# A change to a kernel

A Trainium2 kernel in raw Bass. Each change is traced through the code before it is run; then its result is given, and at the end why.

## The inputs

From the reference program:

~~~python
D_MODEL = 1024
BATCH = 1
SEQ = 1024
DEPTH = 1
DEC_BATCH = 8
DEC_SEQ = 4
PAST_LEN = 512
PAGE_SIZE = 128
CONV_W = D_MODEL // 4
POOL_W = D_MODEL // 4
N_HEADS = 8
HEAD_DIM = (D_MODEL - CONV_W - POOL_W) // N_HEADS
NSA_W = N_HEADS * HEAD_DIM
KV_HEADS = 2
GQA_GROUP = N_HEADS // KV_HEADS
KV_W = KV_HEADS * HEAD_DIM
CONV_WIDTH = 31
CONV_BUF = CONV_WIDTH - 1
POOL_WINDOWS = (2, 4, 8, 16)
POOL_GROUP_W = POOL_W // len(POOL_WINDOWS)
POOL_BUF = max(POOL_WINDOWS) - 1
CMP_STRIDE = 16
CMP_BLOCK = 2 * CMP_STRIDE
SLC_BLOCK = 64
SLC_TOPK = 16
WINDOW = 512
Q_BLOCK = 128
NUM_BUCKETS = 32
MAX_DISTANCE = 128
D_FF = -(-(8 * D_MODEL) // (3 * 256)) * 256
EPS = 1e-6
NEG = -1e30
FORCE = 1e4
OFF_POOL = 2 * CONV_W
OFF_Q = OFF_POOL + POOL_W
OFF_KV = OFF_Q + NSA_W
OFF_GATE = OFF_KV + 6 * KV_W
IN_W = OFF_GATE + 3 * N_HEADS
kernel_name = 'hybrid_conv_pool_nsa_decoder_step'
~~~

The reference program's inputs, by name, type and shape:

~~~text
x_prompt: float32 [1, 1024, 1024]
x_sample: float32 [8, 4, 1024]
cache_cmp_kv: float32 [1, 40, 128, 2, 2, 64]
cache_slc_kv: float32 [1, 40, 128, 2, 2, 64]
cache_win_kv: float32 [1, 8, 512, 2, 2, 64]
state_conv: float32 [1, 8, 30, 256]
state_pool: float32 [1, 8, 15, 256]
page_table: int32 [8, 4]
rel_bias: float32 [32, 8]
norm1: float32 [1, 1024]
w_in: float32 [1, 1024, 2072]
conv_dw: float32 [1, 31, 256]
conv_b: float32 [1, 256]
conv_ln_g: float32 [1, 256]
conv_ln_b: float32 [1, 256]
pool_w: float32 [1, 4, 64, 64]
pool_scale: float32 [1, 256]
cmp_pe_k: float32 [1, 32, 64]
cmp_wk: float32 [1, 32, 64, 64]
cmp_pe_v: float32 [1, 32, 64]
cmp_wv: float32 [1, 32, 64, 64]
w_out: float32 [1, 1024, 1024]
norm2: float32 [1, 1024]
w_gu: float32 [1, 1024, 5632]
w_down: float32 [1, 2816, 1024]
final_norm: float32 [1024]
~~~

## The kernel

This version passes the check below. Parts that the changes do not touch are left out, as marked.

~~~python
import math
from contextlib import ExitStack
import numpy as np
import concourse.bass as bass
from concourse import mybir
F32 = mybir.dt.float32
F32R = mybir.dt.float32r
I32 = mybir.dt.int32
ALU = mybir.AluOpType
ACT = mybir.ActivationFunctionType
AX = mybir.AxisListType.X
P = 128
D = 1024
T = 1024
NB, NS = 8, 4
TS = NB * NS
TT = T + TS
NT = T // P
KD = D // P
PAST, PAGE = 512, 128
NPG = PAST // PAGE
CONV_W, POOL_W, NH, HD, KVH = 256, 256, 8, 64, 2
GQ = NH // KVH
CW, CB = 31, 30
PB = 15
# ... lines 26 to 30 left out
KF = DFF // P
EPS, NEG = 1e-6, -1e30
OFF_POOL, OFF_Q = 2 * CONV_W, 2 * CONV_W + POOL_W
OFF_KV = OFF_Q + NH * HD
KVC = 6 * KVH * HD
KVG = KVC + 3 * NH
IN_W = OFF_KV + KVG
NCH = TT // 3
GE, UE = CB + NS, PB + NS
# ... lines 40 to 42 left out
FT = 2
NF = KF // FT
NLOOP = (NF - 3) // 2
WB = KD
WGU, WDN = 2 * FT, KD
# ... lines 48 to 50 left out
C_ID, C_OH, C_MN, C_MW, C_MC = 0, 128, 416, 480, 484
C_GM, C_VA, C_IW, C_FX, C_SEL, C_END = 612, 636, 637, 639, 669, 925
CMPN = 15
KC_L = NB * PAST + TT
KC_N = KC_L // STRIDE - 1
# ... lines 56 to 100 left out
def tile_rows(i):
    return P if i < NT else TS
SJOBS = [(G, br) for G in range(2) for br in range(3)]
NSJ = len(SJOBS)
# ... lines 105 to 108 left out
    cols = [(c, min(P, w - c)) for c in range(0, w, P)]
    return [cols[k:k + 4] for k in range(0, len(cols), 4)]
BOTH = 2
ORDER = [(0, 1), (0, 2), (BOTH, 0), (1, 1), (1, 2)]
# ... lines 113 to 138 left out
JOBS = [x for _, _, jobs, _ in steps() for x in jobs]
JOB = {x: k for k, x in enumerate(JOBS)}
NJ = len(JOBS)
LASTJOB = {n: k for k, (n, _) in enumerate(JOBS)}
def score_places():
    places, last, at = [], [0] * 4, 0
# ... lines 145 to 157 left out
U_Q, U_K, U_V, U_G = 6, 10, 14, 16
# ... lines 159 to 166 left out
            keys += [("P", j, k) for k in range(len(s_groups(j)))]
# ... lines 168 to 194 left out
def build(nc, A, out):
    ctx = ExitStack()
    with ctx:
        def sem(name):
            return ctx.enter_context(nc.semaphore(name))
        def at(name, shape, offset, dt=F32):
            return nc.alloc_sbuf_tensor_at(name, shape, dt, offset=offset)
# ... lines 202 to 205 left out
        bank = [t[:, 512 * k:512 * k + 512] for t in (psA, psB, psC, psD) for k in range(2)]
        scores = [psA, psB]
        cpk = at("cpk", [P, C_END], 16512)
        avg = at("avg", [P, P], 20224)
        featT = at("featT", [P, KD, TT], 20736)
        gB = at("gB", [P, D], 54528)
        small = at("small", [P, 64], 58624)
        nmax = at("nmax", [P, 4], 58880)
        mhalf, epsc = small[:, 0:1], small[:, 1:2]
        stat, ms, rstd = small[:, 2:11], small[:, 11:20], small[:, 20:29]
# ... lines 216 to 220 left out
        ident = cpk[:, C_ID:C_ID + P]
        M_Q, M_K, M_C, M_Z, M_S, M_L = 58912, 75808, 84256, 92704, 121376, 125952
# ... lines 223 to 303 left out
                wide[:, pj - 2, b, :].rearrange("p (n c) -> p n c", n=NPG)
        fH = at("fH", [P, KD, TT], M_Q, F32R)
        fL = at("fL", [P, KD, TT], M_Z, F32R)
# ... lines 307 to 323 stand in the diff
            "tri_in table_mm table_ev stab_mm stab_ev fvec_ev fvec_out btab_in tsel_done prep "
            "sq_done ms_done rstd_done xn_done turn_x evac_xa evac_xd state_turn state_ev "
            "z_mm zH_done zL_done sig_done glu_done uq_ev kv_ev kvt_mm kvt_a kvt_d perm_done valid_done last_out "
            "dve pool pairsum pool_d conv_done mean_mm yc_done sq2_done var_mm std_done norm_done silu_in lin_done "
# ... lines 328 to 340 stand in the diff
            if key in DRAINED_D:
                eng.wait_ge(s["turn_drain_d"], DRAINED_D[key])
            else:
                eng.wait_ge(s["turn_drain"], DRAINED_A[key])
        def z_order(m):
            return (1, 2, 0) if m == U_V + 1 else (0, 1, 2)
# ... lines 347 to 358 left out
        def ffn_order(eng, gu, dn):
            gu(0, WB)
            gu(1, WB + WGU)
            at = WB + 2 * WGU
            with eng.Fori(0, NLOOP) as t:
                for x in range(2):
                    w = t * (2 * (WGU + WDN)) + (at + (WGU + WDN) * x)
                    dn(t * 2 + x, w)
                    gu(t * 2 + (x + 2), w + WDN)
            f = 2 * NLOOP
            at += f * (WGU + WDN)
            dn(f, at)
            gu(f + 2, at + WDN)
            dn(f + 1, at + WDN + WGU)
            dn(f + 2, at + 2 * WDN + WGU)
        @block.sync
        def _(sp):
            def load_x(dst, i):
                n = tile_rows(i)
                src = A["x_prompt"][0, P * i:P * i + P, :] if i < NT else A["x_sample"].rearrange("b t d -> (b t) d")
                return sp.dma_start(dst[0:n, :], src)
# ... lines 380 to 458 left out
            def load_pages(pj):
# ... lines 460 to 462 left out
                for b in range(4):
# ... lines 464 to 470 left out
                    else:
                        sp.dma_start(slot[:, :, :], A["cache_win_kv"][0, 4 * G + b].rearrange(
# ... lines 473 to 478 left out
            sp.wait_ge(s["score_mm"], NSJ + NJ)
            def raw(w, par):
# ... lines 481 to 492 stand in the diff
                             ).then_inc(s[f"raw_in{m % 2}"], 16)
                for g in range(KVH):
# ... lines 495 to 500 stand in the diff
                for x in range(2 * FT):
                    c = (x % 2) * DFF + P * (x // 2)
                    sp.dma_start(raw(w + x, x % 2), w_gu[:, :, bass.ds(f * (FT * P) + c, P)]).then_inc(s[f"raw_in{x % 2}"], 48)
            def load_dn(f, w):
                for m in range(KD):
# ... lines 506 to 518 stand in the diff
        @block.tensor
        def _(pe):
            def turn_tile(dst, src, n):
                return pe.transpose(dst, src, ident[0:n, 0:n])
            def turn_norm(xs, done, filled, eva, evd, between):
                for i in range(NT + 1):
                    n = tile_rows(i)
                    pe.wait_ge(s[done], i + 1)
                    if i >= 2:
                        pe.wait_ge(s[eva], i - 1)
                        pe.wait_ge(s[evd], i - 1)
                    for k in range(KD):
                        b = bank[4 + 2 * (i % 2) + k // 4]
                        mm = turn_tile(b[:, P * (k % 4):P * (k % 4) + n], xs[i % 2][0:n, P * k:P * k + P], n)
                    mm.then_inc(s[filled], 1)
                    between(i)
            def tables():
# ... lines 536 to 538 left out
                for c in range(CMPN):
                    at = -(CBLK - 1) - STRIDE * (c - 8) - DLO
                    mm = pe.matmul(bank[1][:, NH * c:NH * c + NH], distt[:, at:at + P], rbias, start=True, stop=True)
                mm.then_inc(s["table_mm"], 1)
            def states():
# ... lines 544 to 550 left out
                for c in range(2):
                    mm = turn_tile(bank[7][:, 120 * c:120 * c + 120], stin[0:120, 2, P * c:P * c + P], 120)
                mm.then_inc(s["state_turn"], 1)
# ... lines 554 to 558 left out
            def z_chunk(m, n):
                c0, w = chunks[n]
                if n == 0 and m == U_V + 1:
                    pe.wait_ge(s["std_done"], 1)
                for k in range(KD):
                    for wt, mv in ((zH, xH), (zH, xL), (zL, xH)):
                        mm = pe.matmul(bank[3 * (m % 2) + n][:, 0:w], wt[:, m % 2, k, :], mv[:, k, c0:c0 + w],
# ... lines 566 to 754 left out
            def p_score(n, r):
# ... lines 756 to 761 left out
                else:
# ... lines 763 to 767 left out
                    for c in range(0, w, half_w):
                        cols = slice(k0 + c, k0 + c + half_w)
                        pe.matmul(sc[:, c:c + half_w], qS[:, g, r, :], kH[:, br - 1, g, cols], start=True, stop=False)
                        mm = pe.matmul(sc[:, c:c + half_w], qS[:, g, r, :], kL[:, br - 1, g, cols], start=False, stop=True)
                mm.then_inc(s["score_mm"], 1)
            def p_values(n, x):
# ... lines 774 to 777 left out
                if br == 0:
                    mm = pe.matmul(o, vcBD, pt, start=False, stop=False)
                else:
                    first = x == 0 and (g, br) == ORDER[0]
                    if first and i == 0:
                        pe.wait_ge(s["v_pad"], 4)
                    elif first:
                        pe.wait_ge(s["o_ev"], i)
                    kt = x if br == 1 else i + 1 - g_width(n) // P + x
                    vc = 256 * br + P * g
                    mm = pe.matmul(o, kvtok[:, kt, vc:vc + P], pt, start=first,
                                   stop=((g, br) == ORDER[-1] and x == len(g_tiles(n)) - 1))
                mm.then_inc(s["probT_used"], 1)
# ... lines 791 to 806 left out
            def unit_chunk(par, nk, mH, mL, n, ready):
                at, cw = chunks[n]
                for k in range(nk):
                    ready(n, k)
                    for wt, mv in ((wH, mH), (wH, mL), (wL, mH)):
                        mm = pe.matmul(bank[3 * par + n][:, 0:cw], wt[:, par, k, :], mv[:, k, at:at + cw],
                                       start=(k == 0 and mv is mH and wt is wH), stop=(k == nk - 1 and wt is wL))
                if n == 2:
                    mm.then_inc(s["unit_mm"], 1)
            def unit(w, par, nk, mH, mL, free, ready=lambda n, k: None):
                pe.wait_ge(s["wL_done"], w + 1)
# ... lines 818 to 865 stand in the diff
                last = not isinstance(f, int) or f < NF - 1
                pe.wait_ge(s["aL_done"], (f + 1) * (3 * FT))
                par = dn_par[0] % 2
                dn_par[0] += 1
                for m in range(KD):
                    if m >= 2 or not last:
                        D_ = f * KD + (m - 2)
# ... lines 873 to 889 stand in the diff
                sc_.wait_ge(s[f"z_in{m % 3}"], 32 * (m // 3 + 1))
                if m >= 2:
                    sc_.wait_ge(s["z_mm"], 3 * (m - 1))
                w = P if m < U_G else 3 * NH
                sc_.copy(zH[:, m % 2, :, 0:w], zraw[:, m % 3, :, 0:w]).then_inc(s["zH_done"], 1)
            def evac_x(p):
                n = tile_rows(p)
                sc_.wait_ge(s["turn_x"], p + 1)
                for hf in range(2):
# ... lines 899 to 916 left out
            for m in range(NU):
# ... lines 918 to 920 left out
                for x, n in enumerate(z_order(m)):
                    c0, w = chunks[n]
# ... lines 923 to 936 left out
                    elif m < U_G:
                        if m == U_V and n == 0:
                            sc_.wait_ge(s["fvec_out"], 16)
                        dst = (keysC, keysT, valsT)[(m - U_K) // 2][:, (m - U_K) % 2]
# ... lines 941 to 1054 left out
            def p_exp(n, r):
# ... lines 1056 to 1073 left out
                sc_.activation(prob(n, r)[:, 0:w], p_scores(n, r)[:, 0:w], ACT.Exp,
                               bias=nmax[:, job % 4:job % 4 + 1], scale=-1.0, accum_out=psums[q % 4][:, r:r + 1]).then_inc(s["exp_done"], 1)
            def out_tile(i):
                sc_.wait_ge(s["probT_used"], OUT_AFTER[i] + 1)
                sc_.copy(featT[:, 4:8, P * i:P * i + P], bank[6].rearrange("p (r t) -> p r t", r=GQ)
                         ).then_inc(s["o_ev"], 1)
            def round_w(w, par, nk):
                sc_.wait_ge(s[f"raw_in{par}"], half(w, par) * 48 + 48)
                if not (isinstance(w, int) and w < 2):
                    sc_.wait_ge(s["unit_mm"], w - 1)
                sc_.copy(wH[:, par, 0:nk, :], wraw[:, par, 0:nk, :]).then_inc(s["wH_done"], 1)
            late_exp = []
            for _, _, jobs, tiles in steps():
# ... lines 1087 to 1089 left out
                for n, x in tiles:
# ... lines 1091 to 1098 left out
                    else:
                        nturn[0] += 1
                    for o, last in OUT_AFTER.items():
# ... lines 1102 to 1115 stand in the diff
                    sc_.wait_ge(s["o_ev"], NT)
                sc_.copy(fH[:, k, :], featT[:, k, :]).then_inc(s["mixH_done"], 1)
# ... lines 1118 to 1141 stand in the diff
                for x in range(2 * FT):
# ... lines 1143 to 1154 stand in the diff
                            sc_.copy(aH[:, par, x // 2, at:at + cw], hid[:, n, :]).then_inc(s["aH_done"], 1)
            def dn(f, w):
                for m in range(KD):
                    if m < KD - 1:
                        round_w(w + (m + 1), (m + 1) % 2, FT)
                    elif not isinstance(f, int) or f < NF - 3 + 1:
                        round_w(w + KD, 0, KD)
                    elif f < NF - 1:
# ... lines 1163 to 1171 stand in the diff
            def link(op):
                chain[0] += 1
                op.then_inc(s["dve"], 1)
                dve.wait_ge(s["dve"], chain[0])
            dve.memset(mhalf, -0.5)
            dve.memset(epsc, EPS)
            dve.memset(avg[:, :], 1.0 / CONV_W)
            dve.memset(rbias[32:33, :], 1.0).then_inc(s["prep"], 1)
            def tables():
                dve.wait_ge(s["table_mm"], 1)
                dve.tensor_scalar(fvec, bank[0][0:NH, 0:BAND], -1.0, None, ALU.mult).then_inc(s["fvec_ev"], 1)
# ... lines 1183 to 1194 left out
            def states():
                dve.wait_ge(s["state_turn"], 1)
                for c in range(2):
                    for k in range(2):
                        dst = smp(glu[:, c, :], CB + T, GE, 0, CB)[:, 4 * k:4 * k + 4]
# ... lines 1200 to 1206 left out
            def norm(xs, outs, sq_, ms_, rs_, xn_, filled, evd, gain, base, free, between=lambda i: None, ahead=0):
                for i in range(-ahead, NT + 3):
                    a = i + ahead
                    if a <= NT:
                        dve.wait_ge(s[sq_], base + a + 1)
                        n = tile_rows(a)
                        dve.tensor_scalar(ms[0:n, a:a + 1], stat[0:n, a:a + 1], 1.0 / D, EPS, ALU.mult, ALU.add
                                          ).then_inc(s[ms_], 1)
                    if i < 0:
                        continue
                    n = tile_rows(i)
                    if i >= 2 and filled:
                        p, n1 = i - 2, tile_rows(i - 2)
                        dve.wait_ge(s[filled], p + 1)
                        if callable(evd):
                            evd(p)
                        else:
                            dve.tensor_copy(featT[:, 4:8, P * p:P * p + n1],
                                            bank[5 + 2 * (p % 2)].rearrange("p (k t) -> p k t", k=4)[:, :, 0:n1]
                                            ).then_inc(s[evd], 1)
                    if i <= NT:
                        dve.wait_ge(s[rs_], base + i + 1)
                        if i == 0:
                            dve.wait_ge(s[gain], 16)
                        free(i)
                        dve.scalar_tensor_tensor(out=outs[i % len(outs)][0:n, :], in0=xs(i)[0:n, :], scalar=rstd[0:n, i:i + 1],
                                                 in1=gB[0:n, :], op0=ALU.mult, op1=ALU.mult).then_inc(s[xn_], 1)
                    between(i)
# ... lines 1235 to 1242 left out
            def rest_z(m):
                dve.wait_ge(s["zH_done"], m + 1)
                w = P if m < U_G else 3 * NH
                dve.tensor_tensor(zL[:, m % 2, :, 0:w], zraw[:, m % 3, :, 0:w], zH[:, m % 2, :, 0:w].bitcast(F32), ALU.subtract
                                  ).then_inc(s["zL_done"], 1)
# ... lines 1248 to 1303 left out
            for x, (c, k) in enumerate(taps):
                if x % 6 == 5 and nextz <= U_V:
                    rest_z(nextz)
                    nextz += 1
                    if nextz in (10, 12):
                        pooled(nextz // 2 - 5)
                tap(c, k)
# ... lines 1311 to 1316 stand in the diff
                    y, b, o = ybuf[:, c, c0:c0 + w], bank[(6, 7, 3)[n]][:, 0:w], yc[:, c, c0:c0 + w]
                    if c0 == T:
                        y = smp(ybuf[:, c, :], CB + T, GE, 0, NS)
# ... lines 1320 to 1326 stand in the diff
            for c in range(2):
                dve.tensor_tensor(yc[:, c, :], yc[:, c, :], ystd, ALU.mult).then_inc(s["norm_done"], 1)
            rest_z(U_G)
            for i in range(NT + 1):
                n = tile_rows(i)
                dve.wait_ge(s["kvt_mm"], i + 1)
                dve.tensor_copy(kvtok[0:n, i, 4 * P:KVG], bank[6 + i % 2][0:n, 0:2 * P + 3 * NH]).then_inc(s["kvt_d"], 1)
            for kv, dst in ((0, ckT), (1, cvT)):
# ... lines 1335 to 1444 left out
            def group_weights(n):
# ... lines 1446 to 1448 left out
                dve.wait_ge(s["exp_done"], NSJ + LASTJOB[n] + 1)
                if q >= 4:
                    dve.wait_ge(s["scaled"], GQ * (q - 3))
                dve.reciprocal(rc, psums[q % 4]).then_inc(s["sum_read"], 1)
                dve.wait_ge(s["sum_read"], q + 1)
                c = KVC + NH * br + GQ * g
                dve.tensor_tensor(rc, rc, kvtok[:, i, c:c + GQ], ALU.mult).then_inc(s["rec_done"], 1)
                dve.wait_ge(s["rec_done"], q + 1)
            def weigh_head(n, r):
                p = prob(n, r)[:, 0:g_width(n)]
                dve.tensor_scalar(p, p, precs[DENSE[n] % 4][:, r:r + 1], None, ALU.mult).then_inc(s["scaled"], 1)
# ... lines 1460 to 1464 left out
            def link2(op):
                chain[0] += 1
                op.then_inc(s["dve"], 1)
                dve.wait_ge(s["dve"], chain[0])
            def rest_w(w, par, nk):
                dve.wait_ge(s["wH_done"], w + 1)
                dve.tensor_tensor(wL[:, par, 0:nk, :], wraw[:, par, 0:nk, :], wH[:, par, 0:nk, :].bitcast(F32), ALU.subtract
                                  ).then_inc(s["wL_done"], 1)
            for q, r, jobs, tiles in steps():
# ... lines 1474 to 1483 left out
                if r == 3 and rider(q) is not None:
                    c_scale(rider(q))
                for n, x in tiles:
                    if ("t", n, x) in DRAINED_D:
# ... lines 1488 to 1526 stand in the diff
                for x in range(2 * FT):
# ... lines 1528 to 1539 stand in the diff
                            n = y - 1
                            at, cw = chunks[n]
                            dve.wait_ge(s["aH_done"], F * 3 + (n + 1))
                            dve.tensor_tensor(aL[:, par, x // 2, at:at + cw], hid[:, n, :],
                                              aH[:, par, x // 2, at:at + cw].bitcast(F32), ALU.subtract).then_inc(s["aL_done"], 1)
            def dn(f, w):
                for m in range(KD):
                    if m < KD - 1:
                        rest_w(w + (m + 1), (m + 1) % 2, FT)
                    elif not isinstance(f, int) or f < NF - 3 + 1:
                        rest_w(w + KD, 0, KD)
# ... lines 1551 to 1557 stand in the diff
                        y = yT[:, m, at:at + cw]
# ... lines 1559 to 1569 stand in the diff
            def store(dst, src_):
                nst[0] += 1
                pool.dma_start(dst, src_).then_inc(s["stores"], 16)
# ... lines 1573 to 1577 left out
            def rstds(ms_, rs_, base):
                pool.wait_ge(s["prep"], 1)
                for i in range(NT + 1):
                    n = tile_rows(i)
                    pool.wait_ge(s[ms_], base + i + 1)
                    pool.tensor_tensor(rstd[0:n, i:i + 1], ms[0:n, i:i + 1], mhalf[0:n, :], ALU.pow).then_inc(s[rs_], 1)
# ... lines 1584 to 1595 left out
            pool.dma_start(scratch.ap(), fvec[:, None, :].to_broadcast([NH, P, BAND])).then_inc(s["fvec_out"], 16)
# ... lines 1597 to 1670 left out
            def in_turn(op):
                count[0] += 1
                op.then_inc(s["pool"], 1)
                pool.wait_ge(s["pool"], count[0])
            def split_keys(i):
                cols = slice(P * i, P * i + P)
# ... lines 1677 to 1686 left out
                pool.engine_nop().then_inc(s["k_split"], 1)
            def split_queries(i, g):
                gp, other = slice(HD * g, HD * g + HD), slice(HD * (1 - g), HD * (1 - g) + HD)
                q = qT[gp, :, P * i:P * i + P]
                if i:
                    pool.wait_ge(s["score_mm"], NSJ + LASTJOB[GROUPS.index((i - 1, g, 2))] + 1)
                in_turn(pool.tensor_copy(qS[gp, g, :, :], q))
                in_turn(pool.tensor_tensor(qS[other, g, :, :], q, qS[gp, g, :, :].bitcast(F32), ALU.subtract))
                pool.engine_nop().then_inc(s["q_split"], 1)
# ... lines 1696 to 1698 left out
            for n, (i, g, br) in enumerate(GROUPS):
                if g == 0 and br == 1 and i + 1 < NT:
                    pool.wait_ge(s["score_mm"], NSJ + LASTJOB[n] + 1)
                if (g, br) == (0, 1) and i + 1 < NT:
                    split_keys(i + 1)
                elif (g, br) == (0, 2):
                    if i + 1 < NT:
# ... lines 1706 to 1716 stand in the diff
_INS = ["x_prompt", "x_sample", "cache_cmp_kv", "cache_slc_kv", "cache_win_kv", "state_conv", "state_pool",
        "page_table", "rel_bias", "norm1", "w_in", "conv_dw", "conv_b", "conv_ln_g", "conv_ln_b", "pool_w",
        "pool_scale", "cmp_pe_k", "cmp_wk", "cmp_pe_v", "cmp_wv", "w_out", "norm2", "w_gu", "w_down", "final_norm"]
_KVR = KVH * HD * 2
_OUTS = [("y_prompt", (1, T, D), None), ("y_sample", (NB, NS, D), None),
         ("new_cmp_prompt", (T, _KVR), (1, 1, T, 2, KVH, HD)), ("new_slc_prompt", (T, _KVR), (1, 1, T, 2, KVH, HD)),
         ("new_win_prompt", (WINDOW, _KVR), (1, 1, WINDOW, 2, KVH, HD)),
         ("new_conv_prompt", (CB, CONV_W), (1, 1, CB, CONV_W)), ("new_pool_prompt", (PB, POOL_W), (1, 1, PB, POOL_W)),
         ("new_cmp_sample", (TS, _KVR), (1, NB, NS, 2, KVH, HD)), ("new_slc_sample", (TS, _KVR), (1, NB, NS, 2, KVH, HD)),
# ... lines 1726 to 1728 left out
def kernel(**inputs):
# ... lines 1730 to 1734 left out
    feed, A = {}, {}
    for n, a in arrays.items():
        feed[f"in_{n}"] = a
        A[n] = nc.dram_tensor(f"in_{n}", a.shape, mybir.dt.from_np(a.dtype), kind="ExternalInput").ap()
# ... lines 1739 to 1742 left out
~~~

## The check

Each version is built for the chip and then run in the instruction-level simulator with its race detector on. The run must end, and the outputs must be finite and agree with the reference within bounds. A version can fail by a data race, a semaphore race, a deadlock, NaN or inf, wrong values, a read of memory that it has not written, or a refusal by the build. The simulator fills memory that was never written with NaN and refuses most reads of bytes that still belong to an earlier tile.

## Change 1, to the kernel above

~~~diff
--- before.py
+++ after.py
@@ -307,17 +307,21 @@
         wraw = at("wraw", [P, 2, KD, P], 126496)
         wH = at("wH", [P, 2, KD, P], 134688, F32R)
         wL = at("wL", [P, 2, KD, P], 142880, F32R)
-        xt = at("xt", [P, NT + 1, D], 151072)
-        hid = at("hid", [P, 3, NCH], 187936)
-        backT = at("backT", [P, 2, TT], 192160)
-        xn2 = at("xn2", [P, 2, D], 200608)
-        aH = at("aH", [P, 2, FT, TT], 192160, F32R)
-        aL = at("aL", [P, 2, FT, TT], 209056, F32R)
+        xs = [at("xs0", [P, NT + 1, P], 151072), at("xs1", [P, NT + 1, P], 223264)]
+        gH = at("gH", [P, KD, TT], 155680, F32R)
+        gL = at("gL", [P, KD, TT], 189472, F32R)
+        accA = at("accA", [P, 768], 17024)
+        accB = at("accB", [P, TT - 768], 227872)
+        sqs = at("sqs", [P, 2, 384], 54528)
+        gain2 = at("gain2", [P, KD], 57600)
+        rstdB = at("rstdB", [P, TT], 58912)
+        hid = at("hid", [P, 3, NCH], 63136)
+        aH = at("aH", [P, 2, FT, TT], 67360, F32R)
+        aL = at("aL", [P, 2, FT, TT], 84256, F32R)
         yT = featT
-        yflat2 = yT[:, :, :].rearrange("p k t -> p (k t)")
-        yo = [yflat2[:, D * i:D * i + D] for i in range(NT)] + [hid[:, :, :].rearrange("p a b -> p (a b)")[:, 0:D]]
-        aH_sq = yT[:, 0, 0:D]
-        sqb = wraw[:, 1].rearrange("p k n -> p (k n)")
+        xo = at("xo", [P, NT + 1, D], 151072)
+        accf = at("accf", [P, (NT + 1) * P], 189472)
+        sqt = at("sqt", [P, 2, TT], 194080)
         scratch = nc.dram_tensor("bias_scratch", [NH, P, BAND], F32, kind="Internal")
         names = (
             "const_in pack_in table_in table4_in gain_in x_in0 x_in1 x_in2 x_in3 x_in4 x_in5 x_in6 x_in7 x_in8 state_in z_in0 z_in1 z_in2 chan_in poolw_in "
@@ -328,13 +332,17 @@
             "mix_done pool_mm newcols_done last_turn last_ev stores pzero "
             "late_zero turn_fill turn_drain page_in0 page_in1 page_in2 page_in3 cmpw_in0 cmpw_in1 cmpw_in2 cmpw_used cmp_ev posr_in "
             "gate_mm gate_ev qbd_done score_mm score_in exp_done sum_read cmp_scaled turn_drain_d probT_used keys_used out_done rec_done scaled o_ev v_pad k_split q_split prob_zero "
-            "x2_in mixH_done mixL_done raw_in0 raw_in1 wH_done wL_done unit_mm back_ev back_turn x_add "
-            "sq3 ms3 rstd3 xn3 turn3 evac3a evac3d silu_done hid_done aH_done aL_done y_add gain2_in gain3_in "
-            "y_done y_out").split()
+            "x2_in0 x2_in1 x_pad mixH_done mixL_done raw_in0 raw_in1 wH_done wL_done unit_mm third_mm out_ev rest_ev "
+            "acc_done moment_mm sd_done inv_done t_done silu_done up_scaled hid_done aH_done aL_done y_add gain2_in gain3_in "
+            "back_turn x_add sq_y accf_done sum_turn ms3 rstd3 y_done_d y_done_a y_out").split()
         s = {n: sem(n) for n in names}
         cpage = [sem(f"cmp_page{b}") for b in range(NB)]
         block = ctx.enter_context(nc.Block())
         chunks = [(NCH * n, NCH) for n in range(3)]
+        tchunks = [(0, 384), (384, 384), (768, TT - 768)]
+        def acc(n):
+            at, w = tchunks[n]
+            return accA[:, at:at + w] if n < 2 else accB[:, :]
         lnchunks = [(0, 512), (512, 512), (T, TS)]
         POOL_BANKS = ((3, 4, 5), (6, 7, 0))
         def wait_drained(eng, key):
@@ -481,12 +489,21 @@
                 if not (isinstance(w, int) and w < 2):
                     sp.wait_ge(s["wL_done"], w - 1)
                 return wraw[:, par]
+            def load_xs(m):
+                cols = slice(P * m, P * m + P)
+                if m < 2:
+                    sp.wait_ge(s["x_pad"], m + 1)
+                else:
+                    sp.wait_ge(s["unit_mm"], m - 1)
+                sp.dma_start(xs[m % 2][:, 0:NT, :], A["x_prompt"][0, :, cols].rearrange("(i p) n -> p i n", p=P)
+                             ).then_inc(s[f"x2_in{m % 2}"], 16)
+                sp.dma_start(xs[m % 2][0:TS, NT, :], A["x_sample"].rearrange("b t d -> (b t) d")[:, cols]
+                             ).then_inc(s[f"x2_in{m % 2}"], 16)
             for m in range(KD):
-                if m == 2:
-                    sp.wait_ge(s["o_ev"], NT)
-                    for i in range(NT + 1):
-                        load_x(xt[:, i, :], i).then_inc(s["x2_in"], 16)
-                    sp.dma_start(gB[:, :], A["norm2"].to_broadcast([P, D])).then_inc(s["gain2_in"], 16)
+                if m == 0:
+                    load_xs(0)
+                    with nc.allow_non_contiguous_dma(reason="per-channel gain"):
+                        sp.dma_start(gain2[:, :], A["norm2"][0].rearrange("(k p) -> p k", p=P)).then_inc(s["gain2_in"], 16)
                 slot = raw(m, m % 2)
                 cols = slice(P * m, P * m + P)
                 sp.dma_start(slot[:, 0:4, :], A["w_out"][0, 0:512, cols].rearrange("(k p) n -> p k n", p=P)
@@ -495,6 +512,8 @@
                     rows = 512 + GQ * HD * g
                     sp.dma_start(slot[HD * g:HD * g + HD, 4:8, :], A["w_out"][0, rows:rows + GQ * HD, cols].rearrange(
                         "(r d) n -> d r n", d=HD)).then_inc(s[f"raw_in{m % 2}"], 16)
+                if m >= 1:
+                    load_xs(m)
             w_gu = A["w_gu"][0].rearrange("(k p) n -> p k n", p=P)
             w_dn = A["w_down"][0].rearrange("(k p) n -> p k n", p=P)
             def load_gu(f, w):
@@ -506,13 +525,14 @@
                     sp.dma_start(raw(w + m, m % 2)[:, 0:FT, :], w_dn[:, bass.ds(f * FT, FT), P * m:P * m + P]
                                  ).then_inc(s[f"raw_in{m % 2}"], 48)
             ffn_order(sp, load_gu, load_dn)
-            sp.wait_ge(s["xn3"], NT + 1)
+            sp.wait_ge(s["acc_done"], 1)
+            sp.wait_ge(s["rest_ev"], 3 * KD)
             sp.dma_start(gB[:, :], A["final_norm"][None, :].to_broadcast([P, D])).then_inc(s["gain3_in"], 16)
             for i in range(NT + 1):
-                sp.wait_ge(s["y_done"], i + 1)
+                sp.wait_ge(s["y_done_a" if i % 2 else "y_done_d"], i // 2 + 1)
                 n = tile_rows(i)
                 dst = out["y_prompt"][0, P * i:P * i + P, :] if i < NT else out["y_sample"].rearrange("b t d -> (b t) d")
-                sp.dma_start(dst, yo[i][0:n, :]).then_inc(s["y_out"], 16)
+                sp.dma_start(dst, xo[0:n, i, :]).then_inc(s["y_out"], 16)
             sp.wait_ge(s["y_out"], 16 * (NT + 1))
             sp.wait_ge(s["stores"], 16 * STORES)
             sp.wait_ge(s["last_out"], 16 * LASTS)
@@ -818,48 +838,62 @@
                 for n in range(3):
                     free(n)
                     unit_chunk(par, nk, mH, mL, n, ready)
-            def turn_back(u0, srcT, m):
-                for q in range(3):
-                    u = u0 + q
-                    if u >= 2:
-                        pe.wait_ge(s["x_add"], u - 1)
+            def out_unit(m):
+                par = m % 2
+                pe.wait_ge(s["wL_done"], m + 1)
+                pe.wait_ge(s[f"x2_in{par}"], 32 * (m // 2 + 1))
+                for n, (c0, cw) in enumerate(tchunks):
+                    if m >= 2:
+                        pe.wait_ge(s["out_ev"], 3 * (m - 2) + n + 1)
+                        pe.wait_ge(s["rest_ev"], 3 * (m - 2) + n + 1)
+                    b = bank[3 * par + n]
                     for x in range(3):
-                        i = 3 * q + x
-                        n = tile_rows(i)
-                        mm = turn_tile(bank[6 + q0[0] % 2][0:n, P * x:P * x + P], srcT[:, P * i:P * i + n], P)
-                    q0[0] += 1
-                    mm.then_inc(s["back_turn"], 1)
-            q0 = [0]
+                        pe.matmul(b[:, P * x:P * x + P], xs[par][:, 3 * n + x, :], ident, start=(x == 0), stop=False,
+                                  is_transpose=True)
+                    for k in range(KD):
+                        if m == n == 0:
+                            pe.wait_ge(s["mixL_done"], k + 1)
+                        for wt, mv in ((wH, fH), (wH, fL), (wL, fH)):
+                            mm = pe.matmul(b[:, 0:cw], wt[:, par, k, :], mv[:, k, c0:c0 + cw], start=False,
+                                           stop=(k == KD - 1 and wt is wL))
+                    mm.then_inc(s["third_mm" if n < 2 else "unit_mm"], 1)
             pe.wait_ge(s["exp_done"], NSJ + NJ)
-            for m in range(KD + 1):
-                if m < KD:
-                    unit(m, m % 2, KD, fH, fL, lambda n: pe.wait_ge(s["back_ev"], m - 1) if m >= 2 and n == 0 else None,
-                         lambda n, k: pe.wait_ge(s["mixL_done"], k + 1) if m == n == 0 else None)
-                if m >= 1:
-                    pe.wait_ge(s["back_ev"], m)
-                    turn_back(3 * (m - 1), backT[:, (m - 1) % 2, :], m - 1)
-            def gate_between(i):
-                for n, after in ((0, 4), (1, 7), (2, 8)):
-                    if i == after:
-                        pe.wait_ge(s["wL_done"], WB + 1)
-                        pe.wait_ge(s["evac3d"], 3 * n + 3)
-                        unit_chunk(0, KD, fH, fL, n, lambda n, k: None)
-            turn_norm([xn2[:, 0, :], xn2[:, 1, :]], "xn3", "turn3", "evac3a", "evac3d", gate_between)
+            for m in range(KD):
+                out_unit(m)
+            def moments():
+                pe.wait_ge(s["acc_done"], 1)
+                pe.wait_ge(s["out_ev"], 3 * KD)
+                pe.wait_ge(s["rest_ev"], 3 * KD)
+                for n, (c0, cw) in enumerate(tchunks):
+                    pe.matmul(bank[(6, 7, 5)[n]][:, 0:cw], avg[:, :], acc(n), start=True, stop=True).then_inc(s["moment_mm"], 1)
+            def first_gu():
+                pe.wait_ge(s["wL_done"], WB + 1)
+                for n in range(3):
+                    pe.wait_ge(s["out_ev"], 3 * (KD - 2) + n + 1)
+                    pe.wait_ge(s["rest_ev"], 3 * (KD - 2) + n + 1)
+                    unit_chunk(0, KD, gH, gL, n, lambda n, k: pe.wait_ge(s["rest_ev"], 3 * (KD - 1) + n + 1)
+                               if k == KD - 1 else None)
+                    if n == 1:
+                        moments()
             def gu(f, w):
                 for x in range(2 * FT):
                     if isinstance(f, int) and f == x == 0:
+                        first_gu()
                         continue
                     F = f * FT + x // 2
                     if x % 2 == 0:
-                        free = lambda n: pe.wait_ge(s["silu_done"], F * 3 + (n - 2)) if x == 2 else before(f, 6, n)
+                        free = lambda n: pe.wait_ge(s["t_done"], F * 3 + (n - 2)) if x == 2 else before(f, 6, n)
                     else:
                         free = lambda n: pe.wait_ge(s["hid_done"], F * 3 + (n - 2)) if x == 3 else before(f, 7, n)
-                    unit(w + x, x % 2, KD, fH, fL, free)
+                    unit(w + x, x % 2, KD, gH, gL, free)
             def before(f, m, n):
                 if isinstance(f, int) and f == 0:
-                    return
-                if isinstance(f, int) and f == 1:
-                    pe.wait_ge(s["silu_done" if m == 6 else "hid_done"], 3 * (FT - 1) + n + 1)
+                    pe.wait_ge(s["out_ev"], 3 * (KD - 1) + n + 1)
+                    pe.wait_ge(s["rest_ev"], 3 * (KD - 1) + n + 1)
+                    if n == 2:
+                        pe.wait_ge(s["sd_done"], 3)
+                elif isinstance(f, int) and f == 1:
+                    pe.wait_ge(s["t_done" if m == 6 else "hid_done"], 3 * (FT - 1) + n + 1)
                 else:
                     pe.wait_ge(s["y_add"], ((f - 2) * KD + m) * 3 + (n + 2))
             def dn(f, w):
@@ -873,17 +907,31 @@
                         free = lambda n: pe.wait_ge(s["y_add"], D_ * 3 + (n + 2))
                     else:
                         F = f * FT + (2 * FT - 1)
-                        free = lambda n: pe.wait_ge(s["silu_done" if m == 0 else "hid_done"], F * 3 + (n + 1))
+                        free = lambda n: pe.wait_ge(s["t_done" if m == 0 else "hid_done"], F * 3 + (n + 1))
                     unit(w + m, m % 2, FT, aH[:, par], aL[:, par], free)
                     if isinstance(f, int) and f == NF - 1 and m >= 2:
                         turn_y(m - 2)
             def turn_y(m):
                 pe.wait_ge(s["y_add"], 3 * (KD * (NF - 1) + m + 1) + 1)
-                turn_back(3 * (KD + m), yT[:, m, :], m)
+                for q in range(3):
+                    u = 3 * m + q
+                    if u >= 2:
+                        pe.wait_ge(s["x_add"], u - 1)
+                    for x in range(3):
+                        i = 3 * q + x
+                        n = tile_rows(i)
+                        mm = turn_tile(bank[6 + u % 2][0:n, P * x:P * x + P], yT[:, m, P * i:P * i + n], P)
+                    mm.then_inc(s["back_turn"], 1)
             dn_par = [0]
             ffn_order(pe, gu, dn)
             turn_y(KD - 2)
             turn_y(KD - 1)
+            for n in range(3):
+                pe.wait_ge(s["accf_done"], KD + n - 1)
+                for x in range(3):
+                    i = 3 * n + x
+                    mm = turn_tile(bank[n][:, P * x:P * x + P], accf[:, P * i:P * i + P], P)
+                mm.then_inc(s["sum_turn"], 1)
         @block.scalar
         def _(sc_):
             def round_z(m):
@@ -1102,14 +1150,6 @@
                         if last == pu - 2:
                             out_tile(o)
             out_tile(NT - 1)
-            def square(base, i):
-                n = tile_rows(i)
-                at = (NT + 1) * (base - 1) + i
-                if at:
-                    sc_.wait_ge(s["sq3"], at)
-                sc_.activation(sqb2[base - 1][0:n, :], xt[0:n, i, :], ACT.Square, accum_out=stat[0:n, i:i + 1]
-                               ).then_inc(s["sq3"], 1)
-            sqb2 = [aH_sq, sqb]
             sc_.wait_ge(s["stores"], 16 * STORES)
             for k in range(KD):
                 if k == 4:
@@ -1118,24 +1158,17 @@
             for m in range(KD):
                 if m >= 1:
                     round_w(m + 1, (m + 1) % 2, KD)
-                sc_.wait_ge(s["unit_mm"], m + 1)
-                if m >= 2:
-                    sc_.wait_ge(s["back_turn"], 3 * (m - 1))
-                for n, (at, w) in enumerate(chunks):
-                    op = sc_.copy(backT[:, m % 2, at:at + w], bank[3 * (m % 2) + n][:, 0:w])
-                op.then_inc(s["back_ev"], 1)
-            sc_.wait_ge(s["x_add"], 3 * KD)
-            square(1, 0)
-            square(1, 1)
-            for i in range(NT + 1):
-                n = tile_rows(i)
-                if i + 2 <= NT:
-                    square(1, i + 2)
-                sc_.wait_ge(s["turn3"], i + 1)
-                for hf in range(2):
-                    op = sc_.copy(fH[:, 4 * hf:4 * hf + 4, P * i:P * i + n],
-                                  bank[4 + 2 * (i % 2) + hf].rearrange("p (k t) -> p k t", k=4)[:, :, 0:n])
-                op.then_inc(s["evac3a"], 1)
+                if m == 0:
+                    sc_.wait_ge(s["mixL_done"], KD)
+                    sc_.wait_ge(s["gain2_in"], 16)
+                for n, (at, w) in enumerate(tchunks):
+                    if n < 2:
+                        sc_.wait_ge(s["third_mm"], 2 * m + n + 1)
+                    else:
+                        sc_.wait_ge(s["unit_mm"], m + 1)
+                    b = bank[3 * (m % 2) + n][:, 0:w]
+                    sc_.activation(gH[:, m, at:at + w], b, ACT.Copy, scale=gain2[:, m:m + 1])
+                    sc_.copy(yT[:, m, at:at + w], b).then_inc(s["out_ev"], 1)
             def gu(f, w):
                 par = gu_par[0] % 2
                 gu_par[0] += 1
@@ -1143,12 +1176,15 @@
                     F = f * FT + x // 2
                     nxt_dn = x == 2 * FT - 1 and not (isinstance(f, int) and f == 0)
                     round_w(w + (x + 1), (x + 1) % 2, FT if nxt_dn else KD)
-                    sc_.wait_ge(s["unit_mm"], w + (x + 1))
+                    if isinstance(f, int) and f == x == 0:
+                        for n, (at, cw) in enumerate(tchunks):
+                            sc_.wait_ge(s["moment_mm"], n + 1)
+                            sc_.activation(rstdB[:, at:at + cw], bank[(6, 7, 5)[n]][:, 0:cw], ACT.Sqrt, bias=epsc,
+                                           scale=CONV_W / D).then_inc(s["sd_done"], 1)
                     for n in range(3):
                         if x % 2 == 0:
-                            if not (isinstance(f, int) and f == 0 and x == 0):
-                                sc_.wait_ge(s["aL_done"], F * 3 + (n - 2))
-                            sc_.activation(hid[:, n, :], bank[n][:, 0:NCH], ACT.Silu).then_inc(s["silu_done"], 1)
+                            sc_.wait_ge(s["t_done"], F * 3 + (n + 1))
+                            sc_.activation(hid[:, n, :], hid[:, n, :], ACT.Silu).then_inc(s["silu_done"], 1)
                         else:
                             sc_.wait_ge(s["hid_done"], F * 3 + (n + 1))
                             at, cw = chunks[n]
@@ -1163,9 +1199,21 @@
                         round_w(w + KD, 0, FT)
             gu_par = [0]
             ffn_order(sc_, gu, dn)
-            sc_.wait_ge(s["x_add"], 6 * KD)
-            for i in range(NT + 1):
-                square(2, i)
+            base = 3 * KD * (NF - 1) + 1
+            for m in range(KD - 1):
+                sc_.wait_ge(s["y_add"], base + 3 * (m + 1))
+                if m >= 2:
+                    sc_.wait_ge(s["accf_done"], m - 1)
+                sc_.activation(sqt[:, m % 2, :], yT[:, m, :], ACT.Square).then_inc(s["sq_y"], 1)
+            m = KD - 1
+            sc_.wait_ge(s["accf_done"], m - 2)
+            for n, (at, cw) in enumerate(tchunks):
+                sc_.wait_ge(s["y_add"], base + 3 * m + min(n + 2, 3))
+                sc_.activation(sqt[:, m % 2, at:at + cw], yT[:, m, at:at + cw], ACT.Square).then_inc(s["sq_y"], 1)
+            sc_.wait_ge(s["x_add"], 3 * KD)
+            for i in range(1, NT, 2):
+                sc_.wait_ge(s["rstd3"], i // 3 + 1)
+                sc_.activation(xo[:, i, :], xo[:, i, :], ACT.Copy, scale=rstd[:, i:i + 1]).then_inc(s["y_done_a"], 1)
         @block.vector
         def _(dve):
             chain = [0]
@@ -1311,6 +1359,7 @@
             assert nextz == U_V
             dve.wait_ge(s["dve"], chain[0])
             dve.engine_nop().then_inc(s["conv_done"], 1)
+            rest_z(U_V)
             dve.wait_ge(s["mean_mm"], 1)
             for n, (c0, w) in enumerate(lnchunks):
                 for c in range(2):
@@ -1320,7 +1369,6 @@
                         b, o = (v.rearrange("p (b t) -> p b t", t=NS) for v in (b, o))
                     op = dve.tensor_tensor(o, y, b, ALU.subtract)
             op.then_inc(s["yc_done"], 1)
-            rest_z(U_V)
             rest_z(U_V + 1)
             dve.wait_ge(s["std_done"], 1)
             link(dve.reciprocal(ystd, ystd))
@@ -1488,39 +1536,31 @@
                         turn_copy(("t", n, x))
             for w in range(2):
                 rest_w(w, w, KD)
-            def add_back(u0, m, par):
+            def scale_back(m):
                 cols = slice(P * m, P * m + P)
                 for q in range(3):
-                    dve.wait_ge(s["back_turn"], u0 + q + 1)
-                    b = bank[6 + (u0 + q) % 2].rearrange("p (x n) -> p x n", n=P)
+                    dve.wait_ge(s["back_turn"], 3 * m + q + 1)
+                    b = bank[6 + (3 * m + q) % 2].rearrange("p (x n) -> p x n", n=P)
                     k = 3 if q < 2 else 2
-                    x = xt[:, 3 * q:3 * q + k, cols]
-                    op = dve.tensor_tensor(x, x, b[:, 0:k], ALU.add)
+                    op = dve.tensor_tensor(xo[:, 3 * q:3 * q + k, cols], b[:, 0:k],
+                                           gB[:, cols][:, None, :].to_broadcast([P, k, P]), ALU.mult)
                     if q == 2:
-                        op = dve.tensor_tensor(xt[0:TS, NT, cols], xt[0:TS, NT, cols], b[0:TS, 2], ALU.add)
+                        op = dve.tensor_tensor(xo[0:TS, NT, cols], b[0:TS, 2], gB[0:TS, cols], ALU.mult)
                     op.then_inc(s["x_add"], 1)
             for k in range(KD):
                 dve.wait_ge(s["mixH_done"], k + 1)
                 dve.tensor_tensor(fL[:, k, :], featT[:, k, :], fH[:, k, :].bitcast(F32), ALU.subtract
                                   ).then_inc(s["mixL_done"], 1)
-            dve.wait_ge(s["x2_in"], 16 * (NT + 1))
-            for m in range(KD + 1):
-                rest_w_at = m + 1
-                if 1 <= m < KD:
-                    rest_w(rest_w_at, rest_w_at % 2, KD)
+            dve.wait_ge(s["gain2_in"], 16)
+            for m in range(KD):
                 if m >= 1:
-                    add_back(3 * (m - 1), m - 1, 0)
-            dve.wait_ge(s["x_add"], 3 * KD)
-            def rest_norm(i):
-                n = tile_rows(i)
-                dve.wait_ge(s["evac3a"], i + 1)
-                for hf in range(2):
-                    o = (slice(None), slice(4 * hf, 4 * hf + 4), slice(P * i, P * i + n))
-                    op = dve.tensor_tensor(fL[o], bank[4 + 2 * (i % 2) + hf].rearrange("p (k t) -> p k t", k=4)[:, :, 0:n],
-                                           fH[o].bitcast(F32), ALU.subtract)
-                op.then_inc(s["evac3d"], 1)
-            norm(lambda i: xt[:, i, :], [xn2[:, 0, :], xn2[:, 1, :]], "sq3", "ms3", "rstd3", "xn3", "turn3", rest_norm,
-                 "gain2_in", 0, lambda i: dve.wait_ge(s["turn3"], i - 1) if i >= 2 else None)
+                    rest_w(m + 1, (m + 1) % 2, KD)
+                for n, (c0, cw) in enumerate(tchunks):
+                    dve.wait_ge(s["out_ev"], 3 * m + n + 1)
+                    o = gH[:, m, c0:c0 + cw]
+                    dve.scalar_tensor_tensor(out=gL[:, m, c0:c0 + cw], in0=bank[3 * (m % 2) + n][:, 0:cw],
+                                             scalar=gain2[:, m:m + 1], in1=o.bitcast(F32), op0=ALU.mult,
+                                             op1=ALU.subtract).then_inc(s["rest_ev"], 1)
             def gu(f, w):
                 par = gu_par[0] % 2
                 gu_par[0] += 1
@@ -1528,12 +1568,22 @@
                     F = f * FT + x // 2
                     nxt_dn = x == 2 * FT - 1 and not (isinstance(f, int) and f == 0)
                     rest_w(w + (x + 1), (x + 1) % 2, FT if nxt_dn else KD)
+                    if isinstance(f, int) and f == x == 0:
+                        for n, (c0, cw) in enumerate(tchunks):
+                            dve.wait_ge(s["sd_done"], n + 1)
+                            dve.reciprocal(rstdB[:, c0:c0 + cw], rstdB[:, c0:c0 + cw]).then_inc(s["inv_done"], 1)
+                        dve.wait_ge(s["inv_done"], 3)
+                    dve.wait_ge(s["unit_mm"], w + (x + 1))
                     if x % 2 == 0:
+                        for n, (c0, cw) in enumerate(chunks):
+                            if not (isinstance(f, int) and f == x == 0):
+                                dve.wait_ge(s["aL_done"], F * 3 + (n - 2))
+                            dve.tensor_tensor(hid[:, n, :], bank[n][:, 0:NCH], rstdB[:, c0:c0 + cw], ALU.mult
+                                              ).then_inc(s["t_done"], 1)
                         continue
-                    dve.wait_ge(s["unit_mm"], w + (x + 1))
                     for y in range(4):
                         if y < 3:
-                            dve.wait_ge(s["silu_done"], F * 3 + (y + 1))
+                            dve.wait_ge(s["up_scaled"], F * 3 + (y + 1))
                             dve.tensor_tensor(hid[:, y, :], bank[3 + y][:, 0:NCH], hid[:, y, :], ALU.mult
                                               ).then_inc(s["hid_done"], 1)
                         if y >= 1:
@@ -1551,7 +1601,9 @@
                     elif f < NF - 1:
                         rest_w(w + KD, 0, FT)
                     if isinstance(f, int) and f == NF - 1 and m >= 2:
-                        add_back(3 * (KD + m - 2), m - 2, 0)
+                        if m == 2:
+                            dve.wait_ge(s["gain3_in"], 16)
+                        scale_back(m - 2)
                     dve.wait_ge(s["unit_mm"], w + (m + 1))
                     dve.wait_ge(s["y_add"], (f * KD + m) * 3 + 1)
                     for n, (at, cw) in enumerate(chunks):
@@ -1559,11 +1611,19 @@
                         dve.tensor_tensor(y, y, bank[3 * (m % 2) + n][:, 0:cw], ALU.add).then_inc(s["y_add"], 1)
             gu_par = [0]
             ffn_order(dve, gu, dn)
-            add_back(3 * (2 * KD - 2), KD - 2, 0)
-            add_back(3 * (2 * KD - 1), KD - 1, 0)
-            dve.wait_ge(s["x_add"], 6 * KD)
-            norm(lambda i: xt[:, i, :], yo, "sq3", "ms3", "rstd3", "y_done", None, None, "gain3_in", NT + 1,
-                 lambda i: None, ahead=1)
+            scale_back(KD - 2)
+            scale_back(KD - 1)
+            for n in range(3):
+                t = slice(3 * n, 3 * n + 3)
+                dve.wait_ge(s["sum_turn"], n + 1)
+                link2(dve.tensor_reduce(stat[:, t], bank[n][:, 0:3 * P].rearrange("p (x n) -> p x n", n=P), AX, ALU.add))
+                dve.tensor_scalar(ms[:, t], stat[:, t], 1.0 / D, EPS, ALU.mult, ALU.add).then_inc(s["ms3"], 1)
+            dve.wait_ge(s["x_add"], 3 * KD)
+            for i in range(0, NT + 1, 2):
+                n = tile_rows(i)
+                dve.wait_ge(s["rstd3"], i // 3 + 1)
+                dve.tensor_scalar(xo[0:n, i, :], xo[0:n, i, :], rstd[0:n, i:i + 1], None, ALU.mult
+                                  ).then_inc(s["y_done_d"], 1)
         @block.gpsimd
         def _(pool):
             nst = [0]
@@ -1706,11 +1766,44 @@
                         split_queries(i + 1, 0)
                 elif (g, br) == (1, 2) and i + 1 < NT:
                     split_queries(i + 1, 1)
-            rstds("ms3", "rstd3", 0)
-            pool.wait_ge(s["mixL_done"], KD)
-            pool.wait_ge(s["sq3"], NT + 1)
-            pool.memset(yT[:, :, :], 0.0).then_inc(s["y_add"], 1)
-            rstds("ms3", "rstd3", NT + 1)
+            pool.wait_ge(s["score_mm"], NSJ + NJ)
+            pool.memset(xs[0][:, NT, :], 0.0).then_inc(s["x_pad"], 1)
+            pool.wait_ge(s["o_ev"], NT)
+            pool.memset(xs[1][:, NT, :], 0.0).then_inc(s["x_pad"], 1)
+            for m in range(KD):
+                for n, (c0, cw) in enumerate(tchunks):
+                    pool.wait_ge(s["out_ev"], 3 * m + n + 1)
+                    y = yT[:, m, c0:c0 + cw]
+                    sq = acc(n) if m == 0 else sqs[:, n % 2, 0:cw]
+                    in_turn(pool.tensor_tensor(sq, y, y, ALU.mult))
+                    if m:
+                        in_turn(pool.tensor_tensor(acc(n), acc(n), sq, ALU.add))
+            pool.engine_nop().then_inc(s["acc_done"], 1)
+            pool.engine_nop().then_inc(s["y_add"], 1)
+            pool.wait_ge(s["inv_done"], 3)
+            def gu(f, w):
+                for x in range(FT):
+                    F = f * FT + x
+                    for n, (c0, cw) in enumerate(chunks):
+                        pool.wait_ge(s["silu_done"], F * 3 + (n + 1))
+                        pool.tensor_tensor(hid[:, n, :], hid[:, n, :], rstdB[:, c0:c0 + cw], ALU.mult
+                                           ).then_inc(s["up_scaled"], 1)
+            ffn_order(pool, gu, lambda f, w: None)
+            pool.wait_ge(s["unit_mm"], WB + NF * WGU + (NF - 2) * WDN)
+            pool.memset(accf[:, TT:], 0.0)
+            for m in range(1, KD - 1):
+                pool.wait_ge(s["sq_y"], m + 1)
+                first = sqt[:, 0, :] if m == 1 else accf[:, 0:TT]
+                pool.tensor_tensor(accf[:, 0:TT], first, sqt[:, m % 2, :], ALU.add).then_inc(s["accf_done"], 1)
+                pool.wait_ge(s["accf_done"], m)
+            for n, (c0, cw) in enumerate(tchunks):
+                pool.wait_ge(s["sq_y"], KD + n)
+                a = accf[:, c0:c0 + cw]
+                pool.tensor_tensor(a, a, sqt[:, (KD - 1) % 2, c0:c0 + cw], ALU.add).then_inc(s["accf_done"], 1)
+            for n in range(3):
+                t = slice(3 * n, 3 * n + 3)
+                pool.wait_ge(s["ms3"], n + 1)
+                pool.tensor_tensor(rstd[:, t], ms[:, t], mhalf.to_broadcast([P, 3]), ALU.pow).then_inc(s["rstd3"], 1)
 STORES = 3 + 4 + 1 + NB
 LASTS = 2 + 2 * NB
 NPHYS = 40
~~~

### Trace

1. Inventory, in diff order.
- Buffers: `xt`, `backT`, `xn2` go. New are `xs`, `gH`, `gL`, `accA/accB`, `sqs`, `gain2`, `rstdB`, and the tail's `xo`, `accf`, `sqt`. `hid`, `aH`, `aL` move.
- Semaphores: per-parity `x2_in`, then `x_pad`, `third_mm`, `out_ev`, `rest_ev`, `acc_done`, `moment_mm`, `sd_done`, `inv_done`, `t_done`, `up_scaled` and a tail set. `tchunks` is (384, 384, 288).
- SP: `load_xs`, the `gain2` load, later `gB` load waits, stores from `xo`.
- PE: `out_unit` (transposed x plus matmuls, banks 0-5), `moments` (banks 6, 7, 5), `first_gu`, `turn_y`, final sums into banks 0-2.
- ACT: evacuation to `gH`/`yT`, Sqrt, in-place Silu, tail squares and scaling.
- DVE: `rest_z(U_V)` moves up; `scale_back`, `gL`, `t_done` work; a `gain3_in` wait inside the last `dn`.
- Pool: pads, squares, the `rstdB` factor, tail sums.

2. Space in bytes. `xs0` 151072+4608=155680; `gH` +33792=189472; `gL` +33792=223264; `xs1` +4608=227872; `accB` +1152=229024. The partition ends at 229376, so it fits. `accA` is 17024..20096: it leaves `ident` (to 17024) and `avg` (20224) alone. `sqs` ends at 57600, `gain2` at 57632, inside `gB`. `rstdB` 58912..63136, `hid` to 67360, `aH` to 84256 and `aL` to 101152 overlay `fH`/`fL`.

3. Is `xs` complete before PE reads it? Pool zeroes slot NT and raises `x_pad`; `load_xs` waits `x_pad` m+1, then two DMAs add 32. PE waits `32 * (m // 2 + 1)`. For m=2 the reload waits `unit_mm` 1, so unit 0 has finished with slot 0. At m=7 it waits 6, unit 5. Rows 32..127 of slot NT stay zero. Closed.

4. Does the residual survive in PSUM? Transpose x=0 has `start=True`, clearing the bank's bits; x=1,2 overwrite clear columns. The Trainium skill's PSUM page says an fp32 transpose sets the bits, so the following `start=False` matmuls add. Operands are fp32 in and fp32 out. Bank reuse at m=2 waits `out_ev` and `rest_ev` n+1, matching m=0.

5. Is `featT` overwritten too soon? ACT waits `mixL_done` KD before writing `yT`. DVE reads each PSUM bank only after `out_ev`, so ACT and DVE do not meet there. `gL` subtracts `gH` from the same product of bank and `gain2`. Pool squares `yT` after `out_ev`, with `in_turn` between dependent operations; `y_add` becomes 1 only after the last square, which protects `yT` from the first `dn` add.

6. `first_gu`: chunk 0 covers columns 0..352 and waits `rest_ev` 19, then 22 for k=7; chunk 1 ends at 704, inside the first two tchunks; chunk 2 waits 24. `moments` waits 24 for both, so bank 5 is free. `avg` is 1/256, and `scale=CONV_W / D` gives sum/1024. Unit 9's third chunk waits `sd_done` 3 before bank 5. `rstdB` is written after `moment_mm`, when all reads of `fH` by the out units are over.

7. The gate chain. F=0: DVE writes `hid` after `unit_mm` 9, ACT does Silu, Pool multiplies by `rstdB`, DVE multiplies by bank 3+y. F=1: DVE waits `aL_done` n+1, PE waits `t_done` n+1. Mathematically silu(g·r)·r·u is right. A middle trip, f=4, uses F=8 and 9 with the same differences. Pool's `gu` order has f=0,1, then 2..9, then 10, matching NF=11.

8. Could the moved `rest_z(U_V)` block? It waits `zH_done` 15, which depends on `z_mm` 39. Where PE places the mean matmuls among the z chunks is left out, so this stays undecided and carries no verdict.

9. The last `dn`. DFF=2816, so KF=22, NF=11, NLOOP=4. Let w be the first weight index of `dn(10, w)`: 8 + 11·4 + 10·8 = 132. Loads run over indices 132..139.
SP calls `ffn_order(sp, load_gu, load_dn)` to its end, and only then waits `acc_done` and `rest_ev` and starts the `gB` load that raises `gain3_in`.
Each load passes `raw(w + m, m % 2)`, which does `sp.wait_ge(s["wL_done"], w - 1)` on its own index:
- index 137 (m=5): `wL_done` 136;
- index 138 (m=6): 137;
- index 139 (m=7): 138.

10. Where does DVE stop? `wL_done` rises once per `rest_w`, so it is v+1 after index v. In `dn(10, 132)`:
- m=0: `rest_w(133)`, count 134;
- m=1: `rest_w(134)`, count 135;
- m=2: `rest_w(135)`, count 136, then `dve.wait_ge(s["gain3_in"], 16)`.
Nothing after this runs on DVE until the wait passes. SP passes index 137 at 136 and stops at index 138, needing 137. Count 137 comes from `rest_w(136)` at m=3 on DVE, behind the `gain3_in` wait.

11. Can another path open the cycle? The only printed increment of `gain3_in` is on SP's load after `ffn_order`; the old code had it in that position too, but its consumer stood after DVE's `ffn_order`. `wL_done` is raised in the FFN only by DVE's `rest_w`. SP's queue is sequential, so it cannot pass its blocked wait. The arithmetic has no slack: all six loads up to index 137 are out, and two remain. SP and DVE hold each other on every schedule.

12. The remaining tail. `accf_done` runs 1..6 over m=1..6, then 7..9; PE's waits 7, 8, 9 match. ACT at m=7 waits 5, which frees `sqt[1]`. `accf` and `sqt` lie in `gL`, `xo` in `xs0`/`gH`, all after the last `gu` unit. These places hold but are not reached to the end.

13. Weighing. The buffer overlays and PSUM handoffs that can be traced are ordered; the one open place is step 8. The wait for `gain3_in` in the last `dn` at m=2 forms a certain cycle with SP's load of index 138. The forecast is a deadlock in the last down projection.

Verdict before the run: it deadlocks (chance of passing: 4 in 100).

### Result

The version deadlocked.

~~~text
DeadlockException: Deadlock detected!
simulate(): machine quiescent with 13 timeline(s) still parked — deadlock:
  Core 0: DVE waits for SP, SP waits for DVE.
  The program has branches, so an instruction said to be still to come may never run.
  Core 0: DVE is stuck at I-12468 (EventSemaphore, just before kernel.py:1545): gain3_in (Sem229) is 0 and must be >= 16. SP I-1199 (DMACopy, kernel.py:530) would add 16, but comes 3 instructions after I-1194, where SP is stuck.
  Core 0: SP is stuck at I-1194 (DMACopy, kernel.py:525): wL_done (Sem212) is 136 and must be >= 137. DVE I-12481 (TensorTensor, kernel.py:1519) would add 1, but comes 9 instructions after I-12468, where DVE is stuck; 3 more instructions would add to it.
  Core 0: PE is stuck at I-8099 (Matmult, kernel.py:542): x_add (Sem231) is 0 and must be >= 1. DVE I-12469 (TensorTensor, kernel.py:1545) would add 1, but comes 1 instruction after I-12468, where DVE is stuck; 23 more instructions would add to it.
  Core 0: PL is stuck at I-13200 (TensorTensor, kernel.py:1797): sq_y (S
~~~

## Trying a fix

Steps 9 to 11 found this cycle: DVE holds at `gain3_in` 0 of 16, SP at `wL_done` 136 of 137, and PE's `x_add` wait is downstream. The message is cut at PL. The `gB` load must precede the last `load_dn`, yet keep its `acc_done` and `rest_ev` waits.

~~~diff
--- before.py
+++ after.py
@@ -522,11 +522,12 @@
                     sp.dma_start(raw(w + x, x % 2), w_gu[:, :, bass.ds(f * (FT * P) + c, P)]).then_inc(s[f"raw_in{x % 2}"], 48)
             def load_dn(f, w):
+                if isinstance(f, int) and f == NF - 1:
+                    sp.wait_ge(s["acc_done"], 1)
+                    sp.wait_ge(s["rest_ev"], 3 * KD)
+                    sp.dma_start(gB[:, :], A["final_norm"][None, :].to_broadcast([P, D])).then_inc(s["gain3_in"], 16)
                 for m in range(KD):
                     sp.dma_start(raw(w + m, m % 2)[:, 0:FT, :], w_dn[:, bass.ds(f * FT, FT), P * m:P * m + P]
                                  ).then_inc(s[f"raw_in{m % 2}"], 48)
             ffn_order(sp, load_gu, load_dn)
-            sp.wait_ge(s["acc_done"], 1)
-            sp.wait_ge(s["rest_ev"], 3 * KD)
-            sp.dma_start(gB[:, :], A["final_norm"][None, :].to_broadcast([P, D])).then_inc(s["gain3_in"], 16)
             for i in range(NT + 1):
                 sp.wait_ge(s["y_done_a" if i % 2 else "y_done_d"], i // 2 + 1)
~~~

SP now issues the `gB` load before index 132, needing nothing from DVE's last `dn`. Both kept waits belong to phases finished before the first `dn` adds, and they still protect `sqs` and `gain2` under `gB`. No buffer or count changes. The tail after `scale_back` has not run yet: the sums in `accf`, the final `rstd` and the `xo` stores recount correctly, but a race or wrong value there could still show. Chance of passing: 82 in 100.

The patched version passed the check.

The pass confirms that `gain3_in` is now reached and that the tail runs to the end in the simulator; the patched version was not run on a chip. The patch cures the cycle and adds no order that blocks, since both guards are met before index 132. "must precede the last `load_dn`" is too strict: the load need only precede the wait before index 138.

## Why change 1 failed

A wait holds back everything later in its engine's stream; the code and the message give this rule. In the passing kernel the load of `gB` also stood after SP's `ffn_order`, but its consumer, the final `norm`, came after DVE's `ffn_order`, so SP's loads never depended on it. A chip would hang too (not run): the Trainium skill's page on debugging hangs names an unsatisfiable set of semaphore waits as a cause.

The trace in hindsight. Steps 9 to 11 decided it and hold. Four increments remained on DVE, from `rest_w(136)` to `rest_w(139)`, which matches the message's one plus three more.

Step 8 rested on left-out PE lines and stayed open; the patched version keeps the moved `rest_z(U_V)` and passes, so it does not block in the simulator. The overlays, PSUM handoffs and tail counts of steps 2 to 7 and 12 are likewise unchanged in the patched version; its pass is on the whole and tests none of them alone.

To carry over. When a wait moves earlier in its engine's stream, check that the increment it waits for does not depend, through any engine, on work that stands behind that wait. Here that means comparing the `gain3_in` load's place on SP with the last `wL_done` value DVE reaches before waiting.
